# A change to a kernel

A Trainium2 kernel in Tile. Each change is traced through the code before it is run; then its result is given, and at the end why.

## The inputs

From the reference program:

~~~python
D_MODEL = 1024
BATCH = 1
SEQ = 512
DEPTH = 2
CHUNK = 64
EPS = 1e-6
HEAD_DIM = 64
H_A = D_MODEL // (2 * HEAD_DIM)
A_PREV_CHUNKS = 8
MAX_REL_DIST = 256
H_B = D_MODEL // (2 * HEAD_DIM)
H_B_KV = H_B // 4
B_WINDOW = 128
B_PREV_CHUNKS = B_WINDOW // CHUNK
ATTN_PROJ = 3 * H_A * HEAD_DIM + H_B * HEAD_DIM + 2 * H_B_KV * HEAD_DIM
D_INNER = 2 * D_MODEL
SSM_HEAD_DIM = 64
SSM_HEADS = D_INNER // SSM_HEAD_DIM
SSM_GROUPS = 4
SSM_STATE = 128
SSM_CONV = 4
SSD_CHUNK = 64
SSM_CONV_CH = D_INNER + 2 * SSM_GROUPS * SSM_STATE
SSM_PROJ = D_INNER + SSM_CONV_CH + SSM_HEADS
D_FF = ((8 * D_MODEL // 3 + 127) // 128) * 128
FFN_CONV = 3
N_A_LAYERS = DEPTH // 2
N_B_LAYERS = DEPTH - N_A_LAYERS
CONV_WIDTH = 31
DIFF_HEADS = 8
DIFF_HEAD_DIM = 64
DIFF_V_DIM = 2 * DIFF_HEAD_DIM
ROT_DIM = DIFF_HEAD_DIM // 4
ROPE_THETA = 500000.0
Q_BLOCK = 128
MEM_TOKENS = 256
MEM_HEADS = 4
MEM_HEAD_DIM = D_MODEL // MEM_HEADS
FFN_HIDDEN = -(-(8 * D_MODEL) // (3 * 256)) * 256
def setup_inputs(seed=0):
    out = dict(first_inputs(seed))
    for name, value in second_inputs(seed + 1).items():
        if name != "x":
            out[name + "_2"] = value
    return out
def setup_inputs(seed=0):
    import zlib
    import numpy as np
    out = dict(_drawn_inputs(seed))
    spreads = {}
    factors = {'q_norm_a': 7.153,
     'k_norm_a': 7.672,
     'q_norm_b': 5.0,
     'k_norm_b': 4.255,
     'ffn_conv_b': 3.245,
     'norm_mix_2': 5.823,
     'norm_mem_2': 8.0,
     'norm_ffn_2': 4.509,
     'norm_final_2': 25.63,
     'conv_b_pw1_2': 8.0,
     'conv_b_dw_2': 4.812,
     'conv_ln_g_2': 4.957,
     'conv_ln_b_2': 8.0,
     'conv_b_pw2_2': 5.491,
     'kv_norm_2': 6.828,
     'diff_lambda_q1_2': 3.634,
     'diff_lambda_k1_2': 7.067,
     'diff_lambda_k2_2': 7.846,
     'diff_subln_g_2': 170.124,
     'sinks': 64.0}
    for name, (base, spread) in spreads.items():
        noise = np.random.default_rng([zlib.crc32(name.encode()), seed]).standard_normal(out[name].shape)
        drawn = base * np.exp(spread * noise) if base else spread * noise
        out[name] = __import__('jax').numpy.asarray(drawn.astype(out[name].dtype))
    for name, factor in factors.items():
        out[name] = (out[name] * factor).astype(out[name].dtype)
    return out
~~~

## The kernel

This version passes the check below. Parts that the changes do not touch are left out, as marked.

~~~python
import math
from contextlib import ExitStack
import numpy as np
import concourse.bass as bass
import concourse.tile as tile
from concourse import mybir
F32 = mybir.dt.float32
F32R = mybir.dt.float32r
I32 = mybir.dt.int32
AF = mybir.ActivationFunctionType
ALU = mybir.AluOpType
AX = mybir.AxisListType
PSUM = bass.MemoryType.PSUM
P = 128
T = 512
D = 1024
KD = D // P
FF = 2816
KF = FF // P
MT = 256
NEG = -1.0e30
LAMBDA_INIT = 0.8 - 0.6 * math.exp(-0.3)
_PRM = [
# ... lines 24 to 30 left out
_OFF = {}
# ... lines 32 to 35 left out
NPRM = _n
_CST = [("ident", 128), ("tri", 128), ("dmask", 512), ("qsel", 64), ("invf", 1), ("sign", 1),
        ("ones", 128), ("bstrip", 8 * 256)]
_COFF = {}
# ... lines 40 to 43 left out
NCST = _n
CST_KEEP = _COFF["bstrip"]
class WeightStream:
    def __init__(self, k, plan, ahead):
        self.k, self.plan, self.ahead = k, plan, ahead
        self.loaded = 0
        self.split = 0
        self.used = 0
        self.raw, self.ready = {}, {}
    def _load(self, upto):
        k = self.k
        while self.loaded < min(upto, len(self.plan)):
            key, src, kt, n, sp = self.plan[self.loaded]
            raw = k.wpool.tile([P, 1024], F32, tag="raw", name=f"raw{self.loaded}", bufs=k.RAW)
            k.nc.sync.dma_start(out=raw[:, : kt * n].rearrange("p (k n) -> p k n", n=n), in_=src)
            self.raw[self.loaded] = raw
            self.loaded += 1
    def _split(self, upto):
        k = self.k
        while self.split < min(upto, len(self.plan)):
# ... lines 64 to 67 left out
            if sp:
                hi = k.wpool.tile([P, 1024], F32R, tag="whi", name=f"whi{i}", bufs=k.SPL)
                lo = k.wpool.tile([P, 1024], F32R, tag="wlo", name=f"wlo{i}", bufs=k.SPL)
# ... lines 71 to 74 left out
            else:
                self.ready[i] = (raw[:, :m].rearrange("p (k n) -> p k n", n=n), None)
            self.split += 1
    def get(self, key, ahead=None):
        i = self.used
        assert self.plan[i][0] == key, (self.plan[i][0], key)
        self.used += 1
        ahead = self.ahead if ahead is None else ahead
        self._load(i + 1 + ahead + 1)
        self._split(i + 1 + ahead)
        return self.ready.pop(i)
class K:
    RAW = 3
    SPL = 3
    FILL_LN = 24
    FILL_STEP = 2.8
    FILL_OFF = 35
    FILL_LEAD = 8
    LATE = 2
    POOL_CONV = (0, 3, 6)
    def __init__(self, ctx, tc, d, out, stop=None):
        self.ctx, self.tc, self.nc, self.d, self.out = ctx, tc, tc.nc, d, out
        self.stop = stop
        self.uid = 0
        tp = lambda **kw: ctx.enter_context(tc.tile_pool(**kw))
        self.cpool = tp(name="const", bufs=1)
        self.wpool = tp(name="weights", bufs=1)
        self.xpool = tp(name="resid", bufs=1)
        self.hpool = tp(name="h", bufs=1)
        self.tpool = tp(name="temps", bufs=2)
        self.ps = tp(name="psum", bufs=2, space=PSUM)
        self.acc_tags = ["acc", "tp", "o"]
        self.acc_i = 0
    def name(self, s):
        self.uid += 1
        return f"{s}_{self.uid}"
    def tmp(self, tag, shape=(P, T), dt=F32, bufs=None, pool=None):
        return (pool or self.tpool).tile(list(shape), dt, tag=tag, name=self.name(tag), bufs=bufs or 2)
    def bank(self, tag):
        return self.ps.tile([P, T], F32, tag=tag, name=self.name(tag), bufs=2)
    def acc(self):
        t = self.acc_tags[self.acc_i % len(self.acc_tags)]
        self.acc_i += 1
        return self.bank(t)
    def prm(self, name, i=0, n=1, rows=P):
        o = _OFF[name] + i
        return self.prm_t[:rows, o : o + n]
    def mm(self, out, lhsT, rhs, start, stop):
        self.nc.tensor.matmul(out=out, lhsT=lhsT, rhs=rhs, start=start, stop=stop)
    def tt(self, out, a, b, op, eng=None):
        (eng or self.nc.vector).tensor_tensor(out=out, in0=a, in1=b, op=op)
    def stt(self, out, a, s, b, op0, op1, eng=None):
        (eng or self.nc.vector).scalar_tensor_tensor(out=out, in0=a, scalar=s, in1=b, op0=op0, op1=op1)
    def ts(self, out, a, s1, op0, s2=None, op1=None, eng=None):
        e = eng or self.nc.vector
        if s2 is None:
            e.tensor_scalar(out=out, in0=a, scalar1=s1, scalar2=None, op0=op0)
        else:
            e.tensor_scalar(out=out, in0=a, scalar1=s1, scalar2=s2, op0=op0, op1=op1)
    def act(self, out, a, func, **kw):
        self.nc.scalar.activation(out=out, in_=a, func=func, **kw)
    def split(self, hi, lo, src):
        self.nc.scalar.copy(out=hi, in_=src)
        self.tt(lo, src, hi.bitcast(F32), ALU.subtract)
    def transpose(self, out, in_):
        n = in_.shape[0]
        self.nc.tensor.transpose(out, in_, self.ident[:n, :n])
    def rsqrt(self, out, v, shape, tag, pool=None):
        nc = self.nc
        s = self.tmp("rs_i" + tag, shape, I32, 1, pool)
        t = self.tmp("rs_t" + tag, shape, F32, 1, pool)
        self.ts(s, v.bitcast(I32), 1, ALU.logical_shift_right)
        self.ts(s, s, -1, ALU.mult, 1597463007, ALU.add)
        y = s.bitcast(F32)
        for it in range(3):
            self.stt(t, y, -0.5, y, ALU.mult, ALU.mult)
            self.tt(t, t, v, ALU.mult)
            self.stt(out, t, 1.5, y, ALU.add, ALU.mult)
            y = out
    def block(self, keys, hi, lo, kts, out, first=True, last=True, n=None):
        kk = 0
        tot = len(kts)
        for key in keys:
            whi, wlo = self.ws.get(key)
            for c in range(whi.shape[1]):
                k = kts[kk]
                self.mm(out, whi[:, c, :], hi[k], first and kk == 0, False)
                self.mm(out, whi[:, c, :], lo[k], False, False)
                self.mm(out, wlo[:, c, :], hi[k], False, last and kk == tot - 1)
                kk += 1
        assert kk == tot
    def proj(self, name, j, hi, lo, pt=None):
        pt = self.acc() if pt is None else pt
        self.block([(name, j)], hi, lo, list(range(len(hi))), pt)
        return pt
    def proj2(self, a, b, hi, lo, tags=None, late=1):
        pts = [self.acc() if tags is None else self.bank(tags[i]) for i in range(2)]
        ws = [self.ws.get(a), self.ws.get(b, self.ws.ahead - 1)]
        n = len(hi)
        for ks in (range(n - late), range(n - late, n)):
            for pt, (whi, wlo) in zip(pts, ws):
                for k in ks:
                    self.mm(pt, whi[:, k, :], hi[k], k == 0, False)
                    self.mm(pt, whi[:, k, :], lo[k], False, False)
                    self.mm(pt, wlo[:, k, :], hi[k], False, k == n - 1)
        return pts
    def proj_tok(self, name, half, hi, lo, evac):
# ... lines 182 to 191 left out
        for t in range(4):
            evac(t, pts[t])
    def stats(self, sq):
        pst = self.bank("sc")
        for j in range(4):
            self.mm(pst[:, j : j + 1], sq[:, j * P : (j + 1) * P], self.ones[:, 0:1], True, True)
        return pst
    def rows(self, col, tag="rbc", bufs=2, pool=None):
        pb = self.bank("sc")
        for j in range(4):
            self.mm(pb[:, j * P : (j + 1) * P], col[:, j : j + 1].to_broadcast([P, P]), self.ident, True, True)
        r = self.tmp(tag, bufs=bufs, pool=pool)
        self.nc.scalar.copy(out=r, in_=pb)
        return r
    def rstd_col(self, sq, n, eps):
        pst = self.stats(sq)
        v = self.tmp("v4", (P, 4))
        self.ts(v, pst[:, :4], 1.0 / n, ALU.mult, eps, ALU.add)
        r = self.tmp("r4", (P, 4))
        self.rsqrt(r, v, (P, 4), "4")
        return r
    def new_h(self):
        self.hhi = [self.hpool.tile([P, T], F32R, tag=f"hhi{k}", name=self.name(f"hhi{k}"), bufs=1) for k in range(KD)]
        self.hlo = [self.hpool.tile([P, T], F32R, tag=f"hlo{k}", name=self.name(f"hlo{k}"), bufs=1) for k in range(KD)]
    def h_tile(self, k, gain):
        g = self.prm(*gain)
        self.act(self.hhi[k], self.x[k], AF.Copy, scale=g)
        self.stt(self.hlo[k], self.x[k], g, self.hhi[k].bitcast(F32), ALU.mult, ALU.subtract)
    def sq_tile(self, k):
        if k == 0:
            self.sq = self.tmp("sqsum", bufs=1)
            self.act(self.sq, self.x[k], AF.Square)
        else:
            s = self.tmp("sqt")
            self.act(s, self.x[k], AF.Square)
            self.tt(self.sq, self.sq, s, ALU.add)
    def x_done(self, k, gain):
        if gain is not None:
            if k == 0:
                self.new_h()
            self.h_tile(k, (gain[0], gain[1] * KD + k))
        self.sq_tile(k)
    def norm_done(self, eps=1e-6):
        self.rcol = self.rstd_col(self.sq, D, eps)
        self.rbc = self.rows(self.rcol)
    def add_resid(self, k, pt, gain):
        self.tt(self.x[k], self.x[k], pt, ALU.add)
        self.x_done(k, gain)
        if gain is None:
            self.act(self.x[k], self.x[k], AF.Copy, scale=self.prm("norm_final_2", k))
    def evac(self, out, pt):
        self.tt(out, pt, self.rbc[: pt.shape[0]], ALU.mult)
    def setup(self):
        nc, d = self.nc, self.d
        self.x = [self.xpool.tile([P, T], F32, tag=f"x{k}", name=f"x{k}", bufs=1) for k in range(KD)]
        self.prm_t = self.cpool.tile([P, NPRM], F32, name="prm")
        self.cst = self.cpool.tile([P, CST_KEEP], F32, name="cst")
# ... lines 249 to 255 left out
        self.identr = self.cpool.tile([P, 32], F32R, name="identr")
        nc.vector.tensor_copy(out=self.identr, in_=self.cst[:, _COFF["ident"] : _COFF["ident"] + 32])
        nc.sync.dma_start(out=self.prm_t[:, 16:], in_=d["prm"][:, 16:])
        c = lambda n, w: self.cst[:, _COFF[n] : _COFF[n] + w]
        self.ident, self.tri, self.dmask, self.qsel = c("ident", P), c("tri", P), c("dmask", T), c("qsel", 64)
        self.invf, self.sign, self.ones = c("invf", 1), c("sign", 1), c("ones", P)
# ... lines 262 to 268 left out
        self.norm_done()
    def softmax_unit(self, key, n):
        pass
    def attention(self):
        nc, d, tc = self.nc, self.d, self.tc
        ctx = ExitStack()
        with ctx:
            pool = ctx.enter_context(tc.tile_pool(name="attn", bufs=1, reuse_waits="tile"))
# ... lines 277 to 279 left out
            pss = self.ps.tile([32, T], F32, tag="sc", name="qkstat", bufs=2)
            tiles = [("kb", 0)] + [("qb", j) for j in range(4)] + [("ka", j) for j in range(4)] + [("qa", j) for j in range(4)]
            pend = []
            def stat(i, sq):
                self.mm(pss, self.qsel[:, 32 - 2 * i : 64 - 2 * i], sq, i == 0, i == 12)
            for i, (nm, j) in enumerate(tiles):
# ... lines 286 to 311 left out
                def fill(h=h, s=s):
                    nc.sync.dma_start(out=s, in_=d["relpos"][h])
                    nc.vector.memset(s[0:64, 448:512], NEG)
# ... lines 315 to 340 left out
            def info(u):
                kind, j, qt = u
                if kind == "a":
                    return 0, (qt + 1) * P
                return max(qt - 1, 0) * P, (1 if qt == 0 else 2) * P
            def s1(u):
                kind, j, qt = u
                k0, n = info(u)
                q = (qa if kind == "a" else qb)[j]
                kk = ka[j] if kind == "a" else kb
                nm = self.tmp("att_m2", (P, 2), bufs=4)
                z = self.tmp("att_z2", (P, 2), bufs=4)
                p = self.tmp("att_p", (P, 2, T), bufs=2, pool=pool)
                psc = [self.bank("sc"), self.bank("sc")]
                for s in range(2):
                    pb = slice(64 * s, 64 * s + 64)
                    self.mm(psc[s][:, :n], q[pb, qt * P : (qt + 1) * P], kk[pb, k0 : k0 + n], True, True)
                for s in range(2):
                    if kind == "a" and qt == 0:
                        strips[2 * j + s][1]()
                    sc = self.tmp("att_s", bufs=2, pool=pool)
                    if kind == "a":
                        bias = strips[2 * j + s][0][:, T - n : T]
                        init = 3.0e38
                    else:
                        bias = bst[:, j + 4 * s, 256 - n : 256]
                        init = nsink[:, j + 4 * s : j + 4 * s + 1]
                    nc.vector.tensor_tensor_reduce(out=sc[:, :n], in0=psc[s][:, :n], in1=bias, scale=-1.0, scalar=init,
                                                   op0=ALU.add, op1=ALU.min, accum_out=nm[:, s : s + 1])
                    m = n
                    if kind == "b":
                        nc.gpsimd.tensor_copy(out=sc[:, n : n + 1], in_=init)
                        m = n + 1
                    self.act(p[:, s, :m], sc[:, :m], AF.Exp, scale=-1.0, bias=nm[:, s : s + 1], accum_out=z[:, s : s + 1])
                st[u] = [p, z]
            def s2(u):
                p, z = st[u]
                _, n = info(u)
                r = self.tmp("att_r2", (P, 2), bufs=4)
                nc.vector.reciprocal(out=r, in_=z)
                for s in range(2):
                    self.ts(p[:, s, :n], p[:, s, :n], r[:, s : s + 1], ALU.mult)
# ... lines 383 to 416 left out
    def pipeline(self, units, stages):
        lag = max(l for _, l in stages)
        for i in range(len(units) + lag):
            for f, l in stages:
                if 0 <= i - l < len(units):
                    f(units[i - l])
    def norm_out(self, name, hi, lo, gain, late=1):
        first = self.proj2((name, 0), (name, 1), hi, lo, late=late)
        for j in range(KD):
            pt = first[j] if j < 2 else self.proj(name, j, hi, lo)
            self.add_resid(j, pt, gain)
        self.norm_done()
    def ffn(self, tag, layer, gain, conv):
        nc, tc = self.nc, self.tc
        with tc.tile_pool(name="ffn" + tag, bufs=1, reuse_waits="tile") as pool:
            mk = lambda tag, shape=(P, T), dt=F32, bufs=1: self.tmp(tag, shape, dt, bufs, pool)
            ahi = [mk(f"ahi{k}", dt=F32R) for k in range(KF)]
            alo = [mk(f"alo{k}", dt=F32R) for k in range(KF)]
            hi, lo = self.hhi, self.hlo
            for j in range(KF):
                if j == 0:
                    pg, pu = self.proj2((tag + "_gate", 0), (tag + "_up", 0), hi, lo)
                else:
                    pg, pu = self.proj(tag + "_gate", j, hi, lo), None
                if conv:
                    g = mk("gpad", (P, T + 2), bufs=2)
                    nc.vector.memset(g[:, 0:2], 0.0)
                    self.evac(g[:, 2:], pg)
                    w = lambda i: self.prm("ffn_conv_w", (layer * 3 + i) * KF + j)
                    c = mk("fc", bufs=2)
                    self.act(c, g[:, 2:], AF.Identity, scale=w(2), bias=self.prm("ffn_conv_b", layer * KF + j))
                    self.stt(c, g[:, 1 : T + 1], w(1), c, ALU.mult, ALU.add)
                    self.stt(c, g[:, 0:T], w(0), c, ALU.mult, ALU.add)
                else:
                    c = mk("fc", bufs=2)
                    self.evac(c, pg)
                self.act(c, c, AF.Silu)
                if pu is None:
                    pu = self.proj(tag + "_up", j, hi, lo)
                u = mk("fu", bufs=2)
                self.evac(u, pu)
                self.tt(u, u, c, ALU.mult)
                self.split(ahi[j], alo[j], u)
            for j in range(KD):
                pt = self.acc()
                keys = [(tag + "_down", 3 * j + c) for c in range(3)]
                if gain is None and j == KD - 1:
                    self.last_block(keys, ahi, alo, pt)
                    return
                self.block(keys, ahi, alo, list(range(KF)), pt)
                self.add_resid(j, pt, gain)
            self.norm_done()
    def merge(self, a, b):
        n, m, j = len(a), len(b), 0
        for i, f in enumerate(a):
            f()
            while j < m and (j + 1) * n <= (i + 1) * m:
                b[j]()
                j += 1
        while j < m:
            b[j]()
            j += 1
    def ssm_dt(self, mk):
        nc = self.nc
        R = (32, T)
        pt = self.acc()
        whi, wlo = self.ws.get(("ssm_dt", 0))
        for k in range(KD):
            self.mm(pt[:32], whi[:, k, :], self.hhi[k], k == 0, False)
# ... lines 486 to 512 left out
        for c in range(4):
            sl = slice(c * P, (c + 1) * P)
            self.ts(w[:, sl], acs[:, sl], acs[:, (c + 1) * P - 1 : (c + 1) * P], ALU.subtract)
        self.act(w, w, AF.Exp, scale=-1.0)
        self.tt(w, w, dt, ALU.mult)
        el = mk("dt_el", (32, 4))
        self.act(el, acs.rearrange("p (c l) -> p c l", l=P)[:, :, P - 1], AF.Exp)
        eld = mk("dt_eld", (32, 4, 32))
        self.tt(eld, self.ident[:32, :32].unsqueeze(1).to_broadcast([32, 4, 32]),
                el.unsqueeze(2).to_broadcast([32, 4, 32]), ALU.mult)
        self.acs_hi, self.acs_lo = mk("acs_hi", R, F32R), mk("acs_lo", R, F32R)
        self.split(self.acs_hi, self.acs_lo, acs)
        def tail():
            pt = self.bank("tp")
            for i, t in enumerate((acs, dt, w)):
                for c in range(4):
                    o = (i * 4 + c) * 32
                    self.transpose(pt[:, o : o + 32], t[:, c * P : (c + 1) * P])
            self.mm(pt[:, 384:512], self.ones[:32, :], eld.rearrange("p a b -> p (a b)"), True, True)
            tok = mk("dt_tok", (P, 4, 4, 32))
            nc.scalar.copy(out=tok.rearrange("p a b c -> p (a b c)"), in_=pt)
            self.acs_tok, self.dt_tok, self.w_tok, self.el_bc = (tok[:, i] for i in range(4))
        return tail
    def ssm(self):
        nc, d, tc = self.nc, self.d, self.tc
        with tc.tile_pool(name="ssm", bufs=1, reuse_waits="tile") as pool:
            mk = lambda tag, shape=(P, T), dt=F32, bufs=1: self.tmp(tag, shape, dt, bufs, pool)
            hi, lo = self.hhi, self.hlo
            xs, bt, ct = {}, {}, {}
            def conv_tile(i, store, key, tag, pt=None):
                def f(pt=pt):
                    pt = self.proj("ssm_xbc", i, hi, lo) if pt is None else pt
                    g = mk("cpad", (P, T + 3), bufs=2)
                    nc.vector.memset(g[:, 0:3], 0.0)
                    self.evac(g[:, 3:], pt)
                    w = lambda t: self.prm("ssm_conv_w", t * 24 + i)
                    c = mk(tag, bufs=2)
                    self.act(c, g[:, 3:], AF.Identity, scale=w(3), bias=self.prm("ssm_conv_b", i))
                    for t in (2, 1, 0):
                        self.stt(c, g[:, t : t + T], w(t), c, ALU.mult, ALU.add)
                    self.act(c, c, AF.Silu)
                    store[key] = c
                return f
            def group_proj(g):
                return ([conv_tile(16 + g, bt, g, "bt"), conv_tile(20 + g, ct, g, "ct")]
                        + [conv_tile(4 * g + j, xs, (g, j), f"xs{j}") for j in range(4)])
            zs, yt, yn = {}, {}, {}
            def z_tile(g, j):
                def f():
                    pt = self.proj("ssm_z", 4 * g + j, hi, lo)
                    z = mk(f"z{j}")
                    self.evac(z, pt)
                    self.act(z, z, AF.Silu)
                    zs[(g, j)] = z
                return f
# ... lines 568 to 583 left out
            def ssd(g):
                st = {}
                B, C = bt[g], ct[g]
# ... lines 587 to 617 left out
                    def f():
                        pt = self.bank("tp")
                        self.mm(pt, st["btok"][:, c * P : (c + 1) * P], st["xw", c], True, True)
                        s = mk(f"s{c}")
                        if c == 0:
                            nc.scalar.copy(out=s, in_=pt)
                        else:
                            v3 = lambda t: t.rearrange("p (h e) -> p h e", e=64)
                            self.tt(v3(s), v3(st["s", c - 1]),
                                    self.el_bc[:, c, 8 * g : 8 * g + 8].unsqueeze(2).to_broadcast([P, 8, 64]), ALU.mult)
                            self.tt(s, s, pt, ALU.add)
                        st["s", c] = s
# ... lines 630 to 634 left out
                        u.append(state(c - 1))
                def head_a(e):
                    def f():
                        h = 8 * g + e
                        pb = self.bank("sc")
                        sel = self.identr[:32, h : h + 1].to_broadcast([32, P])
                        self.mm(pb, sel, self.acs_hi, True, False)
                        self.mm(pb, sel, self.acs_lo, False, True)
                        m = mk("seg", bufs=3)
                        for c in range(4):
                            sl = slice(c * P, (c + 1) * P)
                            self.ts(m[:, sl], pb[:, sl], self.acs_tok[:, c, h : h + 1], ALU.subtract, 0.0, ALU.min)
                        ce = mk("ce", (P, 384), bufs=3)
                        self.act(ce, pb[:, P:], AF.Exp)
                        self.act(m, m, AF.Exp)
                        self.tt(m, m, st["cb"], ALU.mult)
                        self.tt(ce, ce, C[:, P:], ALU.mult, eng=nc.gpsimd)
                        st["m", e], st["ce", e] = m, ce
                    return f
                def pair_b(j):
                    def f():
                        py = self.bank("o")
                        hs = [(e, slice(64 * (e % 2), 64 * (e % 2) + 64), slice(64 * e, 64 * e + 64)) for e in (2 * j, 2 * j + 1)]
                        for c in range(4):
                            sl = slice(c * P, (c + 1) * P)
                            for e, rows, ec in hs:
                                self.mm(py[rows, sl], st["xd", c][:, ec], st["m", e][:, sl], True, c == 0)
                            if c > 0:
                                for e, rows, ec in hs:
                                    self.mm(py[rows, sl], st["s", c - 1][:, ec], st["ce", e][:, (c - 1) * P : c * P], False, True)
                        y = mk(f"y{j}")
                        self.stt(y, xs[(g, j)], self.prm("ssm_d", 4 * g + j), py, ALU.mult, ALU.add)
                        self.tt(y, y, zs[(g, j)], ALU.mult)
                        yt[(g, j)] = y
# ... lines 669 to 684 left out
                def norm():
                    rb = self.rows(self.rstd_col(st["sq"], 512, 1e-6), tag="rbg", bufs=1, pool=pool)
                    yh = [mk(f"yh{j}", dt=F32R) for j in range(4)]
                    yl = [mk(f"yl{j}", dt=F32R) for j in range(4)]
                    for j in range(4):
                        y = yt[(g, j)]
                        self.stt(y, y, self.prm("ssm_norm", 4 * g + j), rb, ALU.mult, ALU.mult)
                        self.split(yh[j], yl[j], y)
                    yn[g] = (yh, yl)
# ... lines 694 to 717 left out
    def mem_kv(self, layer, pool, spill=False):
# ... lines 719 to 722 left out
        else:
            dram = self.ctx.enter_context(self.tc.tile_pool(name="dram", bufs=1, space=bass.MemoryType.DRAM))
            self.kv_dram = [dram.tile([P, KD, MT], F32, name="k1"), dram.tile([P, 2, D], F32, name="v1")]
# ... lines 726 to 731 left out
        def put(dst, dram, pt):
            if spill:
                dst = self.tmp("kvout", pt.shape, F32, 2, pool)
            i = nc.scalar.copy(out=dst, in_=pt)
            if spill:
                nc.scalar.dma_start(out=dram, in_=dst)
            return i
        def kblock(j):
            def f():
                w, _ = self.ws.get((f"mem_k{layer}", j))
                pt = self.acc()
                for k in range(KD):
                    self.mm(pt[:, :MT], w[:, k, :], mT[:, k, :], k == 0, k == KD - 1)
                return put(None if spill else kT[:, j, :], self.kv_dram[0][:, j, :] if spill else None, pt[:, :MT])
            return f
# ... lines 747 to 765 left out
    def conformer(self, fill):
        nc, tc = self.nc, self.tc
        with tc.tile_pool(name="conf", bufs=1, reuse_waits="tile") as pool:
# ... lines 769 to 791 left out
            def tap(j, t):
                w = self.prm("w_dw", t * KD + j)
                if j in self.POOL_CONV:
                    m = mk("tap", bufs=8)
                    self.act(m, us[j][:, t : t + T], AF.Copy, scale=w)
                    self.tt(cv[j], cv[j], m, ALU.add, eng=nc.gpsimd)
                else:
                    self.stt(cv[j], us[j][:, t : t + T], w, cv[j], ALU.mult, ALU.add)
# ... lines 800 to 853 left out
    def mem(self, layer, kT, v):
        nc, tc = self.nc, self.tc
        with tc.tile_pool(name=f"mem{layer}", bufs=1, reuse_waits="tile") as pool:
# ... lines 857 to 867 left out
            def halves(tag, src):
                t = [mk(tag + w, src.shape, F32R, 2) for w in ("hi", "lo")]
                self.split(*t, src)
                return t
            ohi = [mk(f"ohi{k}", dt=F32R) for k in range(8)]
            olo = [mk(f"olo{k}", dt=F32R) for k in range(8)]
            def s1(u):
                kind, h, i = u
                if kind == "q":
                    j = 2 * h + i
                    if j == 0:
                        st["q"] = self.proj2((f"mem_q{layer}", 0), (f"mem_q{layer}", 1), hi, lo, ("acc", "acc"))
                    pt = st["q"][j] if j < 2 else self.proj(f"mem_q{layer}", j, hi, lo, self.bank("o" if j < 4 else "acc"))
                    q[j] = mk("qhi", dt=F32R, bufs=4), mk("qlo", dt=F32R, bufs=4)
                    self.split(*q[j], pt)
                    if i == 0:
                        kv["k", h] = halves("k", kT[:, 2 * h : 2 * h + 2, :])
                    else:
                        kv["v", h] = halves("v", v[:, :, 2 * h * P : 2 * (h + 1) * P])
                    return
                psc = self.bank("sc")
                khi, klo = kv["k", h]
                for a in range(2):
                    sl = slice((2 * i + a) * P, (2 * i + a + 1) * P)
                    o = psc[:, a * MT : (a + 1) * MT]
                    for kk in range(2):
                        qhi, qlo = q[2 * h + kk]
                        self.mm(o, qhi[:, sl], khi[:, kk, :], kk == 0, False)
                        self.mm(o, qhi[:, sl], klo[:, kk, :], False, False)
                        self.mm(o, qlo[:, sl], khi[:, kk, :], False, kk == 1)
                nm = self.tmp("att_m2", (P, 2), bufs=4)
                nc.vector.tensor_reduce(out=nm, in_=psc.rearrange("p (a n) -> p a n", a=2), axis=AX.X, op=ALU.max, negate=True)
                self.tt(nm, nm, qs[:, 2 * i : 2 * i + 2], ALU.mult)
                p = mk("p", bufs=2)
                z = self.tmp("att_z2", (P, 2), bufs=4)
                for a in range(2):
                    sl = slice(a * MT, (a + 1) * MT)
                    self.act(p[:, sl], psc[:, sl], AF.Exp, scale=qs[:, 2 * i + a : 2 * i + a + 1], bias=nm[:, a : a + 1],
                             accum_out=z[:, a : a + 1])
                st[u] = [p, z]
            def s2(u):
                if u[0] == "q":
                    return
                p, z = st[u]
                r = self.tmp("att_r2", (P, 2), bufs=4)
                nc.vector.reciprocal(out=r, in_=z)
                for a in range(2):
                    sl = slice(a * MT, (a + 1) * MT)
                    self.ts(p[:, sl], p[:, sl], r[:, a : a + 1], ALU.mult)
            def s3(u):
                if u[0] == "q":
                    return
                p = st[u][0]
                pt = self.bank("tp")
                for kt in range(2):
                    for a in range(2):
                        o = kt * MT + a * P
                        self.transpose(pt[:, o : o + P], p[:, a * MT + kt * P : a * MT + (kt + 1) * P])
                pT = mk("pThi", dt=F32R, bufs=2), mk("pTlo", dt=F32R, bufs=2)
                self.split(*pT, pt)
                st[u] = pT
            def s4(u):
# ... lines 930 to 934 left out
                if i == 0:
                    ob[h] = [self.bank("o"), self.bank("o")]
                for b in range(2):
                    o = ob[h][b][:, i * MT : (i + 1) * MT]
                    for kt in range(2):
                        vs, ks = slice(b * P, (b + 1) * P), slice(kt * MT, (kt + 1) * MT)
                        self.mm(o, vhi[:, kt, vs], phi[:, ks], kt == 0, False)
                        self.mm(o, vhi[:, kt, vs], plo[:, ks], False, False)
                        self.mm(o, vlo[:, kt, vs], phi[:, ks], False, kt == 1)
                if i == 1:
                    for b in range(2):
                        self.split(ohi[2 * h + b], olo[2 * h + b], ob[h][b])
            self.pipeline(units, [(s1, 0), (s2, 1), (s3, 2), (s4, 3)])
            self.norm_out(f"mem_o{layer}", ohi, olo, ("norm_ffn_2", layer), 2)
    def rope(self, mk):
        nc, d = self.nc, self.d
        pi = mk("osq", dt=I32)
        nc.sync.dma_start(out=pi, in_=d["pos"].broadcast_to([P, T]))
        a, n, r = mk("orb"), mk("rp_n"), mk("rp_r")
        nc.vector.tensor_copy(out=n, in_=pi)
        self.ts(a, n, self.invf, ALU.mult)
        big = 12582912.0
        two_pi = 2.0 * math.pi
        c1 = 6.28125
        c2 = round((two_pi - c1) * 2.0**21) / 2.0**21
        c3 = two_pi - c1 - c2
        self.ts(n, a, 1.0 / two_pi, ALU.mult, big, ALU.add)
        self.ts(n, n, big, ALU.subtract)
        self.stt(r, n, -c1, a, ALU.mult, ALU.add)
        self.stt(r, n, -c2, r, ALU.mult, ALU.add)
        self.stt(r, n, -c3, r, ALU.mult, ALU.add)
        lim = 3.1415925
        cos, sin = mk("rp_cos"), mk("rp_sin")
        self.ts(a, r, lim, ALU.min, -lim, ALU.max)
        self.act(sin, a, AF.Sin)
        self.ts(sin, sin, self.sign, ALU.mult)
        self.ts(r, r, math.pi / 2, ALU.add)
        self.ts(n, r, math.pi, ALU.is_gt, two_pi, ALU.mult)
        self.tt(r, r, n, ALU.subtract)
        self.ts(r, r, lim, ALU.min, -lim, ALU.max)
        self.act(cos, r, AF.Sin)
        return cos, sin
    def diff(self, load):
        nc, tc = self.nc, self.tc
        with tc.tile_pool(name="diff", bufs=1, reuse_waits="tile") as pool:
# ... lines 980 to 985 left out
            mask = list(range(8, 16)) + list(range(8)) + list(range(16, 32))
            def turn(out, pt, f, eng=None):
                raw, sw = mk("rp_n"), mk("rp_r")
                nc.scalar.copy(out=raw, in_=pt)
                nc.vector.stream_shuffle(sw, raw, mask)
                self.stt(out, pt, f, cos, ALU.mult, ALU.mult)
                if eng is None:
                    self.stt(sw, sw, f, sin, ALU.mult, ALU.mult)
                else:
                    self.tt(sw, sw, sinq, ALU.mult, eng=eng)
                self.tt(out, out, sw, ALU.add, eng=eng)
# ... lines 997 to 1013 left out
            for h in range(2):
                self.proj_tok("diff_v", h, hi, lo,
                              lambda t, p: self.act(v[:, t, h * T : (h + 1) * T], p, AF.Copy, scale=self.rcol[:, t : t + 1]))
            self.new_h()
            for k in range(KD):
                self.h_tile(k, ("norm_mix_2", KD + k))
            hi, lo = self.hhi, self.hlo
            units = []
            for j in range(8):
                if j == 0:
                    units.append(("q", 0, 0))
                if j < 7:
                    units.append(("q", j + 1, 0))
                units += [("s", j, qt) for qt in range(4)]
            q, st, ob = {}, {}, {}
            ohi, olo = [], []
            def s1(u):
                kind, j, qt = u
                if kind == "q":
                    pt = self.bank("acc")
                    self.proj("diff_q", j, hi, lo, pt)
                    q[j] = mk("q", bufs=3)
                    turn(q[j], pt, 0.125)
                    return
                n = (qt + 1) * P
                st[u] = []
                z = self.tmp("att_z2", (P, 2), bufs=4)
                for c in range(2):
                    pb = slice(64 * c, 64 * c + 64)
                    psc = self.bank("sc")
                    self.mm(psc[:, :n], q[j][pb, qt * P : (qt + 1) * P], kT[j][pb, :n], True, True)
                    sc = mk("sc", bufs=2)
                    nm = self.tmp("att_m", (P, 1), bufs=4)
                    nc.vector.tensor_tensor_reduce(out=sc[:, :n], in0=psc[:, :n], in1=self.dmask[:, T - n :], scale=-1.0,
                                                   scalar=3.0e38, op0=ALU.add, op1=ALU.min, accum_out=nm)
                    p = mk("p", bufs=4)
                    self.act(p[:, :n], sc[:, :n], AF.Exp, scale=-1.0, bias=nm, accum_out=z[:, c : c + 1])
                    st[u].append(p)
                st[u].append(z)
            def s2(u):
                if u[0] == "q":
                    return
                n = (u[2] + 1) * P
                p0, p1, z = st[u]
                r = self.tmp("att_r2", (P, 2), bufs=4)
                nc.vector.reciprocal(out=r, in_=z)
                self.tt(r[:, 1:2], r[:, 1:2], nlam, ALU.mult)
                self.act(p0[:, :n], p0[:, :n], AF.Copy, scale=r[:, 0:1])
                self.stt(p0[:, :n], p1[:, :n], r[:, 1:2], p0[:, :n], ALU.mult, ALU.add)
            def s3(u):
                if u[0] == "q":
                    return
                n = (u[2] + 1) * P
                p = st[u][0]
                pt = self.bank("tp")
                for c in range(0, n, P):
                    self.transpose(pt[:, c : c + P], p[:, c : c + P])
                pT = mk("pT", bufs=2)
                nc.scalar.copy(out=pT[:, :n], in_=pt[:, :n])
                st[u] = pT
            def s4(u):
                kind, j, qt = u
                if kind == "q":
                    return
                pT = st.pop(u)
                if qt == 0:
                    ob[j] = self.bank("o")
                for kt in range(qt + 1):
                    self.mm(ob[j][:, qt * P : (qt + 1) * P], v[:, kt, j * P : (j + 1) * P], pT[:, kt * P : (kt + 1) * P],
                            kt == 0, kt == qt)
                if qt == 3:
                    sq = mk("osq")
                    self.act(sq, ob[j], AF.Square)
                    st["sq", j] = sq
            def s5(u):
                if u[0] == "s" and u[2] == 3:
                    st["rc", u[1]] = self.rstd_col(st["sq", u[1]], P, 1e-5)
            def s6(u):
                if u[0] == "s" and u[2] == 3:
                    j = u[1]
                    rb = self.rows(st["rc", j], tag="orb", bufs=1, pool=pool)
                    o = mk("osq")
                    self.stt(o, ob[j], gsub, rb, ALU.mult, ALU.mult)
                    ohi.append(mk(f"k{j}", dt=F32R))
                    olo.append(mk(f"olo{j}", dt=F32R))
                    self.split(ohi[j], olo[j], o)
            self.pipeline(units, [(s1, 0), (s2, 1), (s3, 2), (s4, 3), (s5, 4), (s6, 5)])
            load()
            self.norm_out("diff_o", ohi, olo, ("norm_mem_2", 1))
    def last_block(self, keys, hi, lo, pt):
        nc, x7 = self.nc, self.x[KD - 1]
        ws = [self.ws.get(key) for key in keys]
        w = [(whi[:, c, :], wlo[:, c, :]) for whi, wlo in ws for c in range(whi.shape[1])]
        n = len(w)
        for h in range(2):
            sl = slice(h * MT, (h + 1) * MT)
            for k, (whi, wlo) in enumerate(w):
                self.mm(pt[:, sl], whi, hi[k][:, sl], k == 0, False)
                self.mm(pt[:, sl], whi, lo[k][:, sl], False, False)
                self.mm(pt[:, sl], wlo, hi[k][:, sl], False, k == n - 1)
            self.tt(x7[:, sl], x7[:, sl], pt[:, sl], ALU.add)
            sq = self.tmp("sqt")
            self.act(sq[:, :MT], x7[:, sl], AF.Square)
            pst = self.bank("sc")
            for j in range(2):
                o = pst[:, j : j + 1]
                self.mm(o, self.sq[:, h * MT + j * P : h * MT + (j + 1) * P], self.ones[:, 0:1], True, False)
                self.mm(o, sq[:, j * P : (j + 1) * P], self.ones[:, 0:1], False, True)
            v, r = self.tmp("mu4", (P, 4)), self.tmp("r4", (P, 4))
            self.ts(v[:, :2], pst[:, :2], 1.0 / D, ALU.mult, 1e-6, ALU.add)
            self.rsqrt(r[:, :2], v[:, :2], (P, 2), "2")
            pb = self.bank("sc")
            for j in range(2):
                self.mm(pb[:, j * P : (j + 1) * P], r[:, j : j + 1].to_broadcast([P, P]), self.ident, True, True)
            rb = self.tmp("rbc")
            nc.scalar.copy(out=rb[:, :MT], in_=pb[:, :MT])
            for k in range(KD):
                if k == KD - 1:
                    self.stt(x7[:, sl], x7[:, sl], self.prm("norm_final_2", k), rb[:, :MT], ALU.mult, ALU.mult)
                else:
                    eng = nc.gpsimd if k in (1, 4) else nc.vector
                    self.tt(self.x[k][:, sl], self.x[k][:, sl], rb[:, :MT], ALU.mult, eng=eng)
                (nc.sync if k % 2 else nc.scalar).dma_start(out=self.out[k][:, sl], in_=self.x[k][:, sl])
    def dump(self):
        for k in range(KD):
            self.nc.sync.dma_start(out=self.out[k], in_=self.x[k])
    def weights_plan(self):
        d, plan = self.d, []
        def blk(name, arr, js, keys=None, split=True):
            a = d[arr]
            for i, j in enumerate(js):
                plan.append(((name, i if keys is None else keys[i]), a[j], a.shape[2], a.shape[3], split))
        blk("attn_in", "attn_in", range(14))
        blk("attn_va", "attn_va", range(4))
        blk("attn_out", "attn_out", range(8))
        def ffn(tag, g, u, dn):
            for j in range(KF):
                blk(tag + "_gate", g, [j], [j])
                blk(tag + "_up", u, [j], [j])
            for j in range(KD):
                for c, (k0, k1) in enumerate(((0, 8), (8, 16), (16, 22))):
                    a = d[dn]
                    plan.append(((tag + "_down", 3 * j + c), a[j][:, k0:k1, :], k1 - k0, P, True))
# ... lines 1157 to 1172 left out
        def memkv(l):
            blk(f"mem_k{l}", f"mem_k{l}", range(8), split=False)
            blk(f"mem_v{l}", f"mem_v{l}", range(8), split=False)
# ... lines 1176 to 1189 left out
    def run(self):
        self.ws = WeightStream(self, self.weights_plan(), 2)
        self.setup()
        self.attention()
        if self.stop == 1:
            return self.dump()
        self.ffn("f0", 0, ("norm_mix", 1), True)
        if self.stop == 2:
            return self.dump()
        self.ssm()
        if self.stop == 3:
            return self.dump()
        self.ffn("f1", 1, ("norm_mix_2", 0), True)
        if self.stop == 4:
            return self.dump()
        with self.tc.tile_pool(name="kv0", bufs=1, reuse_waits="tile") as kv:
            kT, v, fill = self.mem_kv(0, kv)
            _, _, fill1 = self.mem_kv(1, kv, True)
            self.conformer(fill + fill1)
            if self.stop == 5:
                return self.dump()
            self.mem(0, kT, v)
        if self.stop == 6:
            return self.dump()
        self.ffn("g0", 0, ("kv_norm_2", 0), False)
        if self.stop == 7:
            return self.dump()
        with self.tc.tile_pool(name="kv1", bufs=1, reuse_waits="tile") as kv:
            kT = self.tmp("memK", (P, KD, MT), F32, 1, kv)
            v = self.tmp("memV", (P, 2, D), F32, 1, kv)
            def load():
                self.nc.sync.dma_start(out=kT, in_=self.kv_dram[0])
                self.nc.sync.dma_start(out=v, in_=self.kv_dram[1])
            self.diff(load)
            if self.stop == 8:
                return self.dump()
            self.mem(1, kT, v)
        if self.stop == 9:
            return self.dump()
        self.ffn("g1", 0, None, False)
def body(tc, d, out, stop=None):
    with ExitStack() as ctx:
        K(ctx, tc, d, out, stop).run()
def _col(v):
    v = np.asarray(v)
    return np.ascontiguousarray(v.reshape(-1, P).T)
def _blk(w, n=P):
    w = np.asarray(w)
    k, m = w.shape
    return np.ascontiguousarray(w.reshape(k // P, P, m // n, n).transpose(2, 1, 0, 3))
def _mov(w):
    w = np.asarray(w)
    k, m = w.shape
    return np.ascontiguousarray(w.reshape(k // 256, 2, P, m // 512, 512).transpose(3, 0, 2, 1, 4)).reshape(-1, P, 2, 512)
def _constants():
    c = np.zeros((P, NCST), np.float32)
    p = np.arange(P)
    def put(name, a):
        c[:, _COFF[name] : _COFF[name] + a.shape[1]] = a
# ... lines 1249 to 1264 left out
    lo = np.where(p < 64, 0, 64)
# ... lines 1266 to 1271 left out
def arrange(i):
# ... lines 1273 to 1275 left out
    parts = {
# ... lines 1277 to 1280 left out
        "sinks": np.tile(g["sinks"][0][None, :], (P, 1)),
# ... lines 1282 to 1288 left out
        "lam": np.tile(np.concatenate([g[f"diff_lambda_{n}_2"][0] for n in ("q1", "k1", "q2", "k2")])[None, :], (P, 1)),
        "subln": _col(g["diff_subln_g_2"][0]),
    }
    for nm in ("q_norm_a", "k_norm_a", "q_norm_b", "k_norm_b"):
        parts[nm] = np.tile(g[nm][0], 2)[:, None]
# ... lines 1294 to 1325 left out
def kernel(**inputs):
# ... lines 1327 to 1331 left out
    args = {
        n: nc.dram_tensor(n, a.shape, mybir.dt.from_np(a.dtype), kind="ExternalInput").ap() for n, a in arrays.items()
    }
    out = nc.dram_tensor("out", (KD, P, T), F32, kind="ExternalOutput").ap()
# ... lines 1336 to 1340 left out
~~~

## The check

Each version is built for the chip and then run in the instruction-level simulator with its race detector on. The run must end, and the outputs must be finite and agree with the reference within bounds. A version can fail by a data race, a semaphore race, a deadlock, NaN or inf, wrong values, a read of memory that it has not written, or a refusal by the build. The simulator fills memory that was never written with NaN and refuses most reads of bytes that still belong to an earlier tile. Tile gives a tile its slot at its first write; tiles of one tag take their slots in the order in which the code first writes them, while other ready work may be reordered; a deadlock over slots is found when the kernel is built.

## Change 1, to the kernel above

~~~diff
--- before.py
+++ after.py
@@ -91,6 +91,7 @@
     FILL_OFF = 35
     FILL_LEAD = 8
     LATE = 2
+    SEG_ACT = (1, 3)
     POOL_CONV = (0, 3, 6)
     def __init__(self, ctx, tc, d, out, stop=None):
         self.ctx, self.tc, self.nc, self.d, self.out = ctx, tc, tc.nc, d, out
@@ -459,11 +460,7 @@
                 self.split(ahi[j], alo[j], u)
             for j in range(KD):
                 pt = self.acc()
-                keys = [(tag + "_down", 3 * j + c) for c in range(3)]
-                if gain is None and j == KD - 1:
-                    self.last_block(keys, ahi, alo, pt)
-                    return
-                self.block(keys, ahi, alo, list(range(KF)), pt)
+                self.block([(tag + "_down", 3 * j + c) for c in range(3)], ahi, alo, list(range(KF)), pt)
                 self.add_resid(j, pt, gain)
             self.norm_done()
     def merge(self, a, b):
@@ -530,8 +527,10 @@
                     self.transpose(pt[:, o : o + 32], t[:, c * P : (c + 1) * P])
             self.mm(pt[:, 384:512], self.ones[:32, :], eld.rearrange("p a b -> p (a b)"), True, True)
             tok = mk("dt_tok", (P, 4, 4, 32))
-            nc.scalar.copy(out=tok.rearrange("p a b c -> p (a b c)"), in_=pt)
-            self.acs_tok, self.dt_tok, self.w_tok, self.el_bc = (tok[:, i] for i in range(4))
+            flat = tok.rearrange("p a b c -> p (a b c)")
+            self.act(flat[:, :P], pt[:, :P], AF.Copy, scale=-1.0)
+            nc.scalar.copy(out=flat[:, P:], in_=pt[:, P:])
+            self.nacs_tok, self.dt_tok, self.w_tok, self.el_bc = (tok[:, i] for i in range(4))
         return tail
     def ssm(self):
         nc, d, tc = self.nc, self.d, self.tc
@@ -641,13 +640,19 @@
                         self.mm(pb, sel, self.acs_hi, True, False)
                         self.mm(pb, sel, self.acs_lo, False, True)
                         m = mk("seg", bufs=3)
+                        ce = mk("ce", (P, 384), bufs=3)
+                        self.act(ce, pb[:, P:], AF.Exp)
                         for c in range(4):
                             sl = slice(c * P, (c + 1) * P)
-                            self.ts(m[:, sl], pb[:, sl], self.acs_tok[:, c, h : h + 1], ALU.subtract, 0.0, ALU.min)
-                        ce = mk("ce", (P, 384), bufs=3)
-                        self.act(ce, pb[:, P:], AF.Exp)
-                        self.act(m, m, AF.Exp)
-                        self.tt(m, m, st["cb"], ALU.mult)
+                            if e % 4 in self.SEG_ACT:
+                                self.act(m[:, sl], pb[:, sl], AF.Exp, bias=self.nacs_tok[:, c, h : h + 1])
+                            else:
+                                self.ts(m[:, sl], pb[:, sl], self.nacs_tok[:, c, h : h + 1], ALU.add, 0.0, ALU.min)
+                        if e % 4 in self.SEG_ACT:
+                            self.stt(m, m, 1.0, st["cb"], ALU.min, ALU.mult)
+                        else:
+                            self.act(m, m, AF.Exp)
+                            self.tt(m, m, st["cb"], ALU.mult)
                         self.tt(ce, ce, C[:, P:], ALU.mult, eng=nc.gpsimd)
                         st["m", e], st["ce", e] = m, ce
                     return f
@@ -948,7 +953,7 @@
             self.norm_out(f"mem_o{layer}", ohi, olo, ("norm_ffn_2", layer), 2)
     def rope(self, mk):
         nc, d = self.nc, self.d
-        pi = mk("osq", dt=I32)
+        pi = mk("sinq", dt=I32)
         nc.sync.dma_start(out=pi, in_=d["pos"].broadcast_to([P, T]))
         a, n, r = mk("orb"), mk("rp_n"), mk("rp_r")
         nc.vector.tensor_copy(out=n, in_=pi)
@@ -1025,7 +1030,7 @@
                 if j < 7:
                     units.append(("q", j + 1, 0))
                 units += [("s", j, qt) for qt in range(4)]
-            q, st, ob = {}, {}, {}
+            q, st, ob, ss, rc = {}, {}, {}, {}, {}
             ohi, olo = [], []
             def s1(u):
                 kind, j, qt = u
@@ -1078,62 +1083,37 @@
                 pT = st.pop(u)
                 if qt == 0:
                     ob[j] = self.bank("o")
+                    ss[j] = mk("oss", (P, 4), bufs=2)
+                o = ob[j][:, qt * P : (qt + 1) * P]
                 for kt in range(qt + 1):
-                    self.mm(ob[j][:, qt * P : (qt + 1) * P], v[:, kt, j * P : (j + 1) * P], pT[:, kt * P : (kt + 1) * P],
-                            kt == 0, kt == qt)
-                if qt == 3:
-                    sq = mk("osq")
-                    self.act(sq, ob[j], AF.Square)
-                    st["sq", j] = sq
+                    self.mm(o, pT[:, kt * P : (kt + 1) * P], v[:, kt, j * P : (j + 1) * P], kt == 0, kt == qt)
+                self.act(mk("osq", (P, P), bufs=2), o, AF.Square, accum_out=ss[j][:, qt : qt + 1])
             def s5(u):
                 if u[0] == "s" and u[2] == 3:
-                    st["rc", u[1]] = self.rstd_col(st["sq", u[1]], P, 1e-5)
+                    self.ts(ss[u[1]], ss[u[1]], 1.0 / P, ALU.mult, 1e-5, ALU.add)
+                    rc[u[1]] = mk("orc", (P, 4), bufs=2)
+                    self.rsqrt(rc[u[1]], ss[u[1]], (P, 4), "4")
             def s6(u):
                 if u[0] == "s" and u[2] == 3:
                     j = u[1]
-                    rb = self.rows(st["rc", j], tag="orb", bufs=1, pool=pool)
-                    o = mk("osq")
-                    self.stt(o, ob[j], gsub, rb, ALU.mult, ALU.mult)
+                    o = mk("orb")
+                    v3 = lambda t: t.rearrange("p (q d) -> p q d", q=4)
+                    self.tt(v3(o), v3(ob[j]), rc[j].rearrange("p (q d) -> p q d", d=1).to_broadcast([P, 4, P]), ALU.mult)
+                    pt = self.bank("tp")
+                    for c in range(0, T, P):
+                        self.transpose(pt[:, c : c + P], o[:, c : c + P])
                     ohi.append(mk(f"k{j}", dt=F32R))
                     olo.append(mk(f"olo{j}", dt=F32R))
-                    self.split(ohi[j], olo[j], o)
+                    self.act(ohi[j], pt, AF.Copy, scale=gsub)
+                    self.stt(olo[j], pt, gsub, ohi[j].bitcast(F32), ALU.mult, ALU.subtract)
             self.pipeline(units, [(s1, 0), (s2, 1), (s3, 2), (s4, 3), (s5, 4), (s6, 5)])
             load()
             self.norm_out("diff_o", ohi, olo, ("norm_mem_2", 1))
-    def last_block(self, keys, hi, lo, pt):
-        nc, x7 = self.nc, self.x[KD - 1]
-        ws = [self.ws.get(key) for key in keys]
-        w = [(whi[:, c, :], wlo[:, c, :]) for whi, wlo in ws for c in range(whi.shape[1])]
-        n = len(w)
-        for h in range(2):
-            sl = slice(h * MT, (h + 1) * MT)
-            for k, (whi, wlo) in enumerate(w):
-                self.mm(pt[:, sl], whi, hi[k][:, sl], k == 0, False)
-                self.mm(pt[:, sl], whi, lo[k][:, sl], False, False)
-                self.mm(pt[:, sl], wlo, hi[k][:, sl], False, k == n - 1)
-            self.tt(x7[:, sl], x7[:, sl], pt[:, sl], ALU.add)
-            sq = self.tmp("sqt")
-            self.act(sq[:, :MT], x7[:, sl], AF.Square)
-            pst = self.bank("sc")
-            for j in range(2):
-                o = pst[:, j : j + 1]
-                self.mm(o, self.sq[:, h * MT + j * P : h * MT + (j + 1) * P], self.ones[:, 0:1], True, False)
-                self.mm(o, sq[:, j * P : (j + 1) * P], self.ones[:, 0:1], False, True)
-            v, r = self.tmp("mu4", (P, 4)), self.tmp("r4", (P, 4))
-            self.ts(v[:, :2], pst[:, :2], 1.0 / D, ALU.mult, 1e-6, ALU.add)
-            self.rsqrt(r[:, :2], v[:, :2], (P, 2), "2")
-            pb = self.bank("sc")
-            for j in range(2):
-                self.mm(pb[:, j * P : (j + 1) * P], r[:, j : j + 1].to_broadcast([P, P]), self.ident, True, True)
-            rb = self.tmp("rbc")
-            nc.scalar.copy(out=rb[:, :MT], in_=pb[:, :MT])
-            for k in range(KD):
-                if k == KD - 1:
-                    self.stt(x7[:, sl], x7[:, sl], self.prm("norm_final_2", k), rb[:, :MT], ALU.mult, ALU.mult)
-                else:
-                    eng = nc.gpsimd if k in (1, 4) else nc.vector
-                    self.tt(self.x[k][:, sl], self.x[k][:, sl], rb[:, :MT], ALU.mult, eng=eng)
-                (nc.sync if k % 2 else nc.scalar).dma_start(out=self.out[k][:, sl], in_=self.x[k][:, sl])
+    def final(self):
+        for k in range(KD):
+            eng = self.nc.gpsimd if k in (1, 4, 6) else self.nc.vector
+            self.tt(self.x[k], self.x[k], self.rbc, ALU.mult, eng=eng)
+            (self.nc.sync if k % 2 else self.nc.scalar).dma_start(out=self.out[k], in_=self.x[k])
     def dump(self):
         for k in range(KD):
             self.nc.sync.dma_start(out=self.out[k], in_=self.x[k])
@@ -1227,6 +1207,9 @@
         if self.stop == 9:
             return self.dump()
         self.ffn("g1", 0, None, False)
+        if self.stop == 10:
+            return self.dump()
+        self.final()
 def body(tc, d, out, stop=None):
     with ExitStack() as ctx:
         K(ctx, tc, d, out, stop).run()
~~~

### Trace

1. The diff, hunk by hunk.
 - `SEG_ACT = (1, 3)`: a class constant.
 - `ffn`: the `last_block` branch goes; all eight `_down` blocks use `block` and `add_resid`, then `norm_done`.
 - `ssm_dt` tail: `dt_tok` gets two writes, columns 0:128 negated and 128:512 copied; `acs_tok` becomes `nacs_tok`.
 - `head_a`: `ce` and its Exp move up; for e%4 in (1,3) Exp goes straight from PSUM with a bias, then min 1 and multiply by `cb`.
 - `rope`: `pi` moves from tag `osq` to `sinq`.
 - `diff` s4/s5/s6: `ob` is transposed to [token, d], sums come from `accum_out`; new tags `oss`, `orc`; `osq` is (P,P) with 2 bufs; a `tp` bank and `orb` are used in s6.
 - `last_block` removed, `final` added and called after `g1`, with a stop value 10.

2. Output path. In `ffn("g1", 0, None, False)` j runs 0..7; each trip calls `self.add_resid(j, pt, gain)`. For j = 0: `x[0] += pt`, `x_done` skips `h_tile` and runs `sq_tile(0)`, which writes `self.sq`; then `self.act(self.x[k], self.x[k], AF.Copy, scale=...)` applies the final gain in place. Does the square see the gained x? `sq_tile` is called before the Copy and both are ScalarE reads and writes of the same tile, tracked by Tile, so the square takes the residual. At j = 7 the same holds, and `self.sq` has eight terms.

3. The old code returned before `norm_done`; now it is reached. It sets `rcol` from `stats`, four one-column matmuls into an `sc` bank, and `rbc` from `rows`. Then `final` multiplies each `x[k]` by `self.rbc` and stores `self.out[k]`. The value is x·gain·rstd, which is what `last_block` formed. `rbc` lives in `tpool`, outside the ffn pool, so closing that pool leaves it alone. GpSimd takes k = 1, 4, 6 with three SBUF operands, legal since none is PSUM. Every one of the eight outputs is stored, full width.

4. Weights. `last_block` took three keys at once; `block` takes them in turn, with the same key order `3*j + c`. The assertion `self.plan[i][0] == key` holds, and `_load` and `_split` stop at `len(self.plan)`. With SPL = 3 the earlier halves are released after their matmuls. No slot cycle appears.

5. `dt_tok`. Columns of `pt` are (i*4+c)*32; i = 0 (acs) fills 0:128, i = 1 128:256, i = 2 256:384, and the `eld` product 384:512. `self.act(flat[:, :P], pt[:, :P], AF.Copy, scale=-1.0)` negates exactly i = 0. `nacs_tok = tok[:, 0]` has shape [P, 4, 32], and `[:, c, h:h+1]` is [P,1]. The two writes cover all 512 columns. Does anything still read `acs_tok`? The printed reader was `head_a` only, now renamed. Parts of `ssd` are left out, but no printed line reads the old name.

6. `head_a`, even e: `pb + nacs` then min 0 equals the former `pb - acs` min 0. Odd e, for example e = 1: `m = exp(pb - acs)` per c, four Exp writes of 128 columns, then `stt(m, m, 1.0, st["cb"], ALU.min, ALU.mult)`. Since exp is monotone, min(exp(d),1) = exp(min(d,0)), so the finite values agree. `bias` as a [P,1] SBUF operand with PSUM input is the form ScalarE takes.

7. Can the unclamped Exp overflow? For a column earlier than the row within a 128 chunk, d is the positive sum of up to 127 decrements; above about 88.7 fp32 Exp gives inf. The sizes of dt and A are in inputs not printed. If inf arises, `min` with 1.0 gives 1 before the multiply, so no inf·0 is formed and nothing non-finite leaves `m`. What remains is whether an infinite intermediate is itself rejected. The stated rule on the run names the outputs as finite, and the failure list names NaN or inf more generally. This stays a possible fault, not a shown one.

8. The moved `ce` Exp reads `pb[:, P:]`, complete after the second matmul (`stop` True). `seg`, `ce` tags keep bufs 3 and each is first written once per head. ScalarE and VectorE readers of the one bank are serialised by Tile.

9. `rope`: `pi = mk("sinq", dt=I32)` is 2 KiB per partition, written by DMA and read once by `nc.vector.tensor_copy(out=n, in_=pi)`. `turn` uses a `sinq` tile, whose creation is in a left-out part of `diff`. Made from `sin`, it would be written after `rope` and take the slot after `pi` is read. No reader of `pi` follows the copy.

10. s4. `self.mm(o, pT[:, kt*P:...], v[:, kt, j*P:...], ...)`: the stationary operand is [key, query], the moving one [key, d], so `o` is [query, d], 128 columns in bank `ob[j]`. qt = 0: one matmul, start and stop. qt = 3: four, kt 0..3, start at 0, stop at 3. Could a later start wipe an earlier slice? The Trainium skill's PSUM page says the first-matmul flag clears bits, not data, over the bank; slices 0..2 are closed by then, so their sums stay.

11. `self.act(mk("osq", (P, P), bufs=2), o, AF.Square, accum_out=ss[j][:, qt:qt+1])` reads the slice and writes one column. All four columns of `oss` are written before s5, which runs one lag after s4 of qt = 3. Does the accumulator column need zeroing? `z` in s1 is filled through `accum_out` with no memset and divided directly, so the output overwrites; the page on activation tables describes a sum along the free dimension.

12. s5 scales by 1/128 and adds 1e-5, then `rsqrt` writes `orc`. s6 at lag 5: `v3(ob[j])` [P,4,128] times `rc` broadcast as [P,4,1] to [P,4,P]: group q uses column q, that token block's rstd. One PSUM input, one SBUF input on VectorE, legal.

13. Four transposes of `o` into a `tp` bank give [d, token], full 512 columns. `gsub` per partition then scales d, as before. `ohi` rounds, `olo` takes the remainder from the same `pt`; in1 is SBUF.

14. Slots. `tp` has 2 banks: s3 of trip i, then s6 of the same trip, each released by its own evacuation, which waits on nothing later. `ob[j+2]` needs `ob[j]`, whose last reader is s6; with four s units per head it is written well before. `oss` and `orc` with 2 bufs end in s5 and s6. `orb` frees after the transposes; its rope use ended earlier. `k{j}` is taken for `ohi` after the last score matmul of head j. No cycle closes. Space shrinks at `osq` and grows by 16-byte tiles, padded.

15. Weighing. No certain fault was found. The riskiest access is the Exp of `pb` with `nacs_tok` bias, unbounded above; `self.stt(m, m, 1.0, st["cb"], ALU.min, ALU.mult)` brings it back to at most 1. An inf rejected on the way ranks first among residual risks; the hidden readers of `acs_tok` and `sinq` come after. The forecast is a pass.

Verdict before the run: it passes the check (chance of passing: 74 in 100).

### Result

The version produced NaN or inf.

~~~text
NonfiniteError: dt.float32@sc_822_5639_set:[[512, 128], [1, 128]]_acted has 1733 nonfinite elements, 10.577392578125%
~~~

## Trying a fix

Step 7 found this fault: the unclamped Exp. The `sc` bank `sc_822`, rows 512 apart, is read over 128 columns; its activation has 1733 of 16384 non-finite elements. `ALU.min` comes too late. The repair must clamp the difference before Exp, keeping ScalarE's biased PSUM read.

~~~diff
--- before.py
+++ after.py
@@ -646,12 +646,11 @@
                             sl = slice(c * P, (c + 1) * P)
                             if e % 4 in self.SEG_ACT:
-                                self.act(m[:, sl], pb[:, sl], AF.Exp, bias=self.nacs_tok[:, c, h : h + 1])
+                                self.act(m[:, sl], pb[:, sl], AF.Identity, bias=self.nacs_tok[:, c, h : h + 1])
                             else:
                                 self.ts(m[:, sl], pb[:, sl], self.nacs_tok[:, c, h : h + 1], ALU.add, 0.0, ALU.min)
                         if e % 4 in self.SEG_ACT:
-                            self.stt(m, m, 1.0, st["cb"], ALU.min, ALU.mult)
-                        else:
-                            self.act(m, m, AF.Exp)
-                            self.tt(m, m, st["cb"], ALU.mult)
+                            self.ts(m, m, 0.0, ALU.min)
+                        self.act(m, m, AF.Exp)
+                        self.tt(m, m, st["cb"], ALU.mult)
                         self.tt(ce, ce, C[:, P:], ALU.mult, eng=nc.gpsimd)
                         st["m", e], st["ce", e] = m, ce
~~~

Identity forms the finite difference `pb + nacs_tok`, the minimum bounds it by zero over all four slices, and Exp then gives at most 1 on every head. No tile, bank or byte is added, so slots and space totals stay. The remaining risk is a fault in the rewritten `diff` stages or in `final`, which the run may not have reached; steps 3 and 10 to 14 found none there. A pass is likely. Chance of passing: 87 in 100.

The patched version passed the check.

The run confirms that bounding the difference before Exp removes the fault, and that no other part of change 1 fails this check; the patched version was not run on a chip. The patch takes away the infinite intermediate that the check rejects. Change 1 already brought that value to 1 with its later minimum, so the patch probably only quiets the check and changes no result in substance. Odd heads keep the biased ScalarE read of PSUM but give up the fused `ALU.min, ALU.mult`: one more ScalarE and one more VectorE instruction per odd head. The `self.ts` of the even heads, with its minimum, would also serve them.

## Why change 1 failed

The deciding rule comes from the check's own list, where a version fails by "NaN or inf", and the message confirms it: the result of an activation must be finite on the way too, not only at the outputs. Before change 1 these lines were protected by `ALU.subtract, 0.0, ALU.min`, applied before Exp.

On a chip the code brings inf, or any value above 1, to 1 before `st["cb"]`, so probably only the checker objects (not run).

The trace in hindsight. Step 7 reached the place and let it go. It asked whether "an infinite intermediate is itself rejected" and left it "a possible fault, not a shown one", although it noted that the failure list "names NaN or inf more generally". The printed text already leaned towards rejection before the run.

The size of the difference was then treated as unknowable. The drawn inputs are indeed not printed, but the removed line spoke: its bound at 0 touches only positive exponents, so it pointed to overflow before Exp as a thing it might guard against.

Step 6 proved min(exp(d), 1) = exp(min(d, 0)) for "the finite values" and so left open the values that mattered. Step 15 ranked the inf first among the risks, yet said the later `min` "brings it back" and forecast a pass. The trace named no second fault, and the patched version keeps every edit of change 1 outside the odd heads' Exp and bound.

To carry over. When a change moves a clamp from before an Exp to after it, ask what the unclamped Exp can produce: under a check that rejects inf on the way, a later `min` does not excuse it.
